# A change to a kernel

A Trainium2 kernel in raw Bass. Each change is traced through the code before it is run; then its result is given, and at the end why.

## The inputs

From the reference program:

~~~python
D_MODEL = 2048
BATCH = 1
SEQ = 256
DEPTH = 1
DEC_BATCH = 8
DEC_SEQ = 1
PAST_LEN = 256
PAGE_SIZE = 128
RWKV_HEADS = 16
RWKV_HEAD_DIM = 64
D_RWKV = RWKV_HEADS * RWKV_HEAD_DIM
D_DECAY_LORA = 64
D_ICLR_LORA = 64
D_GATE_LORA = 160
D_RWKV_PROJ = 3 * D_RWKV + D_DECAY_LORA + D_ICLR_LORA + D_GATE_LORA
RWKV_LN_EPS = 64e-5
ATT_HEAD_DIM = 64
ATT_GROUPS = ((128, 1), (512, 4), (2048, 16))
HEADS_PER_GROUP = 4
ATT_HEADS = HEADS_PER_GROUP * len(ATT_GROUPS)
D_ATT = ATT_HEADS * ATT_HEAD_DIM
ROPE_THETA = 10000.0
D_FF = 5632
N_IN = D_RWKV_PROJ + 3 * D_ATT + 2 * D_MODEL
NORM_EPS = 1e-6
NEG_INF = -1e30
kernel_name = "hybrid_rwkv7_dilated_attn_macaron_step"
~~~

The reference program's inputs, by name, type and shape:

~~~text
x_prompt: float32 [1, 256, 2048]
x_sample: float32 [8, 1, 2048]
state_rwkv_shift: float32 [1, 8, 3360]
state_rwkv_wkv: float32 [1, 8, 16, 64, 64]
cache_att_w128: float32 [1, 8, 128, 2, 4, 64]
cache_att_w512: float32 [1, 8, 256, 2, 4, 64]
cache_att_w2048: float32 [1, 8, 256, 2, 4, 64]
ffn1_norm: float32 [1, 2048]
ffn1_w_in: float32 [1, 2048, 11264]
ffn1_w_out: float32 [1, 5632, 2048]
mix_norm: float32 [1, 2048]
w_in: float32 [1, 2048, 9760]
b_gate: float32 [1, 4096]
rwkv_mu: float32 [1, 3360]
rwkv_w0: float32 [1, 1024]
rwkv_w2: float32 [1, 64, 1024]
rwkv_a0: float32 [1, 1024]
rwkv_a2: float32 [1, 64, 1024]
rwkv_g2: float32 [1, 160, 1024]
rwkv_k_k: float32 [1, 1024]
rwkv_k_a: float32 [1, 1024]
rwkv_r_k: float32 [1, 16, 64]
rwkv_ln_w: float32 [1, 1024]
rwkv_ln_b: float32 [1, 1024]
w_branch_rwkv: float32 [1, 1024, 2048]
attn_q_norm: float32 [1, 64]
attn_k_norm: float32 [1, 64]
w_branch_attn: float32 [1, 768, 2048]
w_out: float32 [1, 2048, 2048]
ffn2_norm: float32 [1, 2048]
ffn2_w_in: float32 [1, 2048, 11264]
ffn2_w_out: float32 [1, 5632, 2048]
~~~

## The kernel

This version passes the check below. Parts that the changes do not touch are left out, as marked.

~~~python
from contextlib import ExitStack
import numpy as np
import concourse.bass as bass
from concourse import mybir
F32 = mybir.dt.float32
F32R = mybir.dt.float32r
ACT = mybir.ActivationFunctionType
ALU = mybir.AluOpType
AX = mybir.AxisListType
P = 128
SEQ, DEC = 256, 8
T = SEQ + DEC
# ... lines 13 to 18 left out
HEADS, HD = 16, 64
D_RW = HEADS * HD
# ... lines 21 to 23 left out
A_HEADS, HPG = 12, 4
D_AT = A_HEADS * HD
AT = D_AT // P
GROUPS = ((128, 1), (512, 4), (2048, 16))
# ... lines 28 to 33 stand in the diff
SST_TILE = 24
SBUF_LO, MIX_AT = 16512, 131136
EPS = 1e-6
LN_EPS = 64e-5
DECAY = float(np.exp(-0.5))
SCALE = HD ** -0.5
# ... lines 40 to 49 left out
for f in (1, 2):
    part = []
    for q, kt in enumerate(FFN_PARTS):
        part += [(f"ffn{f}_in{q}", 2 * kt, DT), (f"ffn{f}_out{q}", DT, kt)]
    PHASES += part if f == 2 else part + [
        ("lora", 3, DT), ("qkv", 3 * AT, DT), ("rkv", 3 * RT, DT), ("gates", 2 * DT, DT),
        ("bb", DT, AT), ("ba", DT, RT), ("out", DT, DT)]
# ... lines 57 to 65 left out
def constants():
# ... lines 67 to 69 left out
    c["blocks"] = np.kron(np.eye(2), np.ones((HD, HD)))
# ... lines 71 to 98 left out
        for q0, keys in ((0, P), (P, SEQ)):
# ... lines 100 to 104 left out
CAT, at = {}, 0
# ... lines 106 to 112 left out
PAR, at = {}, 0
# ... lines 114 to 117 left out
KEYS = (P, C, C // 4)
KOFF = (0, P, P + C)
NKEYS = sum(KEYS)
ROWS = 32 * (HPG - 1) + DEC
SOFF = [at + g for g, at in enumerate(KOFF)]
# ... lines 123 to 141 left out
def build(nc, ins, outs, side, xs):
    with ExitStack() as ctx:
        at_free, at_mix, tile = [SBUF_LO], MIX_AT, 4 * T
        def put(name, at, shape, dt=F32):
            return nc.alloc_sbuf_tensor_at(name, [P] + shape, dt, offset=at)
        def sb(name, shape, dt=F32):
            at = at_free[0]
            at_free[0] = at + -(-4 * int(np.prod(shape[1:])) // 32) * 32
            return put(name, at, shape[1:], dt)
# ... lines 151 to 155 left out
        at_x = at_free[0]
# ... lines 157 to 184 left out
        def split_hi(u, i, n):
# ... lines 186 to 188 left out
            act.activation(whi[:, u % RING, 0:n], raw[:, u % RING, 0:n], ACT.Copy).then_inc(hi_done, 1)
# ... lines 190 to 199 left out
        def products(name, n, i, parts, before=None, quarters=(0, 1, 2, 3)):
# ... lines 201 to 206 left out
            for q in quarters:
# ... lines 208 to 210 left out
                for c in range(h // 2, h) if q % 2 else range(h // 2):
                    bank, k, kt, xhi, xlo = tiles[q // 2 * h + c]
# ... lines 213 to 217 left out
                    mm = pe.matmul(bank[:, 0:T], lo, xhi[:, k], start=False, stop=(k == kt - 1))
                if q % 2:
                    mm.then_inc(half_done, 1)
# ... lines 221 to 232 left out
        def h_act(r, n, i=0):
            m = n + BODY * i
            act.activation(hhi[:, m], x[:, m], ACT.Copy, scale=gained(r, n, i)).then_inc(hhi_done, 1)
# ... lines 236 to 245 left out
        def x_squares_dve():
            for q in range(1, 4):
                dve.wait_ge(xsq_done, q + 1)
                dve.tensor_tensor(sq[:, 0:4], sq[:, 0:4], sq[:, 4 * q:4 * q + 4], ALU.add)
                dve.drain()
            dve.tensor_tensor(sq[:, 0:2], sq[:, 0:2], sq[:, 2:4], ALU.add)
            dve.drain()
            dve.tensor_tensor(acc, sq[:, 0], sq[:, 1], ALU.add).then_inc(xsum_done, 1)
        def squares(gp, r):
            for n in range(DT):
# ... lines 256 to 260 left out
                else:
# ... lines 262 to 265 left out
                    gp.tensor_tensor(acc, acc, sqt, ALU.add).then_inc(ssum_done, 1)
# ... lines 267 to 274 left out
        def root_act(r):
            act.wait_ge(ss_done, r + 1)
            act.activation(rstd[:], banks[7][:, 0:T], ACT.Sqrt, scale=1.0 / D, bias=eps[:, 0:1]).then_inc(root_done, 1)
        def rstd_dve(r):
            dve.wait_ge(root_done, r + 1)
            dve.reciprocal(rstd[:], rstd[:])
            dve.drain()
# ... lines 282 to 323 left out
        def ffn_dve(f, r):
            for q in range(len(FFN_PARTS)):
# ... lines 326 to 328 left out
                def hidden(n, i):
# ... lines 330 to 336 left out
                    elif n == 0 and r == 0:
                        x_squares_dve()
                def leave(n, i):
# ... lines 340 to 344 left out
                    else:
                        dve.wait_ge(silu_done, pairs + j + 1 + 2 * i)
                        dve.tensor_tensor(silu[:, slot], silu[:, slot], rstd[:], ALU.mult)
                        dve.drain()
                        block_done(dve, name, n, i)
                        dve.tensor_tensor(prod[:, slot], silu[:, slot], result(name, n)[:, 0:T], ALU.mult).then_inc(evac, 1)
                        dve.drain()
                        dve.tensor_copy(mhi[:, m], prod[:, slot])
                        dve.drain()
                        dve.tensor_tensor(mlo[:, m], prod[:, slot], mhi[:, m].bitcast(F32), ALU.subtract).then_inc(mid_done, 1)
                def add(n, i):
# ... lines 356 to 358 left out
                    dve.scalar_tensor_tensor(x[:, m], result(out, n)[:, 0:T], 0.5, x[:, m], ALU.mult,
                                             ALU.add).then_inc(evac, 1)
                    if last:
                        dve.drain()
                        h_dve(r + 1, n, i)
                walk(dve, name, hidden, BODY if first else 0)
                walk(dve, out, add)
        cst = sb("cst", [P, COS0])
        par = sb("par", [P, NPAR])
        stg = sb("stg", [P, 2, T])
        last = sb("last", [P, 3 * RT + 3, DEC + 1])
        nka = sb("nka", [P, RT])
# ... lines 371 to 378 stand in the diff
        iclr = rkv[:, 3 * RT:]
        kkey = put("kkey", at_mix + 32 * tile, [RT, T])
        wlog = put("wlog", at_mix + 40 * tile, [RT, T])
        lora = put("lora", at_mix + 48 * tile, [3, T])
        at_d = at_mix + 51 * tile
        qkv = put("qkv", at_d, [3 * AT, T])
        ob = qkv[:, 0:AT]
        cossin = put("cossin", at_d + 31296, [2, T])
        qn = put("qn", at_d + 33408, [4, T])
        w2a2 = put("w2a2", at_d + 37632, [D_RW])
        qs = put("qs", at_d + 41728, [2, T])
        kca = put("kca", at_x, [DEC, 2 * NSCORE])
        vca = [put("vca0", at_mix + 8 * tile, [DEC // 2, 3, HPG * HD]), put("vca1", at_d + 19008, [DEC // 2, 3, HPG * HD])]
        qd = put("qd", at_x + 13504, [AT, DEC * DEC])
        pd = put("pd", at_x, [3, HPG, 32])
        vrow = put("vrow", at_x + 3072, [3, P])[0:ROWS]
        ss = put("ss", at_d + 34464, [NSCORE])[0:ROWS]
        smx = put("smx", at_d + 37856, [3])[0:ROWS]
        kvs = put("kvs", at_d + 37888, [AT, SEQ])[0:DEC]
# ... lines 398 to 407 stand in the diff
        ab, ak = mat("ab", at_d, 2 * C), mat("ak", at_d + 4096, 2 * C)
        tm, qm, state = mat("tm", at_d + 8192), mat("qm", at_d + 10240), mat("state", at_d + 12288)
        vt, bt, kt_ = mat("vt", at_d + 14336), mat("bt", at_d + 16384), mat("kt", at_d + 18432)
        m1 = mat("m1", at_d + 20480)
        zm = [mat("zm0", at_mix + 40 * tile), mat("zm1", at_mix + 40 * tile + 2048)]
        w1, um = mat("w1", at_mix + 40 * tile + 4096), mat("um", at_mix + 40 * tile + 6144)
        sst = put("sst", at_d + 25600, [PAIRS, DEC, HD])
        wdec = put("wdec", at_d + 44032, [PAIRS, DEC])
        st = put("st", at_d + 41984, [DEC, HD])
        gates = put("gates", at_d, [2 * DT, T])
        oah = put("oah", at_d + 33792, [RT, T], F32R)
        oal = put("oal", at_mix + 32 * tile, [RT, T], F32R)
        g2a, g2b = put("g2a", at_x + 12672, [D_RW]), put("g2b", at_mix + 40 * tile, [D_RW])
        gn = put("gn", at_mix + 40 * tile + 4096, [2, T])
        mghi, mglo = put("mghi", at_mix, [DT, T], F32R), put("mglo", at_mix + DT * tile, [DT, T], F32R)
        mg = put("mg", at_d + 42240, [2, T])
        def cc(name, lo=0, n=None):
            at, width = CAT[name]
            return cst[:, at + lo:at + (width if n is None else lo + n)]
        def bcast(ap2, n):
            return ap2.unsqueeze(2).to_broadcast([P, ap2.shape[1], n])
        def over(ap2, a):
            return ap2.unsqueeze(1).to_broadcast([P, a, ap2.shape[1]])
# ... lines 431 to 433 left out
        A4 = banks[AUX:AUX + 4]
        def half(p):
            return slice(HD * p, HD * p + HD)
        def by_head(bank):
            return bank[:].rearrange("p (j n) -> p j n", n=C)
# ... lines 439 to 450 left out
        score_pe, score_out, max_done, exp_done, sum_done, prob_done, prob_pe, prob_out, value_pe, value_out, ob_done = map(sem, (
            "score_pe", "score_out", "max_done", "exp_done", "sum_done", "prob_done", "prob_pe", "prob_out", "value_pe", "value_out",
            "ob_done"))
        kk_sq, kk_ss, kk_root, kk_done, cum_done, decay_done, prep, ob_high = map(sem, (
            "kk_sq", "kk_ss", "kk_root", "kk_done", "cum_done", "decay_done", "prep", "ob_high"))
# ... lines 456 to 477 left out
        def mix_pool(gp):
# ... lines 479 to 491 left out
            for q in range(4):
                evicted(gp, *(("lora", 0), ("lora", 1), ("lora", 2), ("qkv", 0))[q])
                gp.dma_start(xs[:, 4 * q:4 * q + 4], x[:, 4 * q:4 * q + 4]).then_inc(x_out, 16)
            gp.wait_ge(x_out, 64)
            for q in range(4):
                evicted(gp, "qkv", 2 + 2 * q)
                gp.dma_start(kca[:, 2 * q:2 * q + 2], ins["kcache"][:, 2 * q:2 * q + 2]).then_inc(cache_in, 16)
            for h in range(2):
                evicted(gp, "qkv", 10 + 2 * h)
# ... lines 501 to 503 left out
            gp.wait_ge(q_add, 2 * AT)
            evicted(gp, "qkv", 3 * AT - 1)
            gp.dma_start(outs["pkv"], qkv[:, AT:3 * AT, 0:SEQ]).then_inc(pkv_out, 16)
            gp.wait_ge(u_act, 1)
            for g in range(3):
                gp.dma_start(outs[f"skv{g}"][:, KOUT[g] - 1].rearrange("b (s f) -> b s f", s=2), kvs[:, g::3]
                             ).then_inc(kvs_out, 16)
            gp.wait_ge(kvs_out, 48)
# ... lines 512 to 518 stand in the diff
                gp.dma_start(sst[:, 2 * q:2 * q + 2], ins["swkv"][:, 2 * q:2 * q + 2]).then_inc(sst_in[q], 16)
            gp.wait_ge(shift_v, 3 * RT + 3)
            gp.dma_start(outs["last"], last[:]).then_inc(mixst, 16)
            for n in range(SPILL):
# ... lines 523 to 546 left out
        def act_shift(m, dst, mu):
            act.wait_ge(evac, BANKS + m[0] + 1)
            act.activation(last[:, mu], pst[:, m[1] % 2, SEQ - 1:T], ACT.Copy)
            act.activation(dst, pst[:, m[1] % 2], ACT.Copy, scale=nmu[:, mu:mu + 1]).then_inc(shift_a, 1)
        def mix_act():
# ... lines 552 to 557 left out
            for n in range(3 * AT):
                hi("qkv", n, 0)
                if n == 0:
                    act.wait_ge(shift_v, 3)
                    act.activation(lora[0:HD, 0], lora[0:HD, 0], ACT.Tanh)
                    act.activation(lora[:, 1:3], lora[:, 1:3], ACT.Sigmoid).then_inc(lora_act, 1)
                if 2 <= n <= 5:
                    for k in range(4 * (n - 2), 4 * (n - 1)):
                        act.wait_ge(lora_pe, k + 1)
                        dst, bias = (wlog, "w0") if k % 2 == 0 else (iclr, "a0")
                        act.activation(dst[:, k // 2], A4[k % 4][:, 0:T], ACT.Sigmoid, bias=pp(bias, k // 2, 1)
                                       ).then_inc(lora_out, 1)
                if 4 <= n < 4 + 2 * AT:
                    t = n - 4
                    evicted(act, "qkv", t)
                    if t >= 4:
                        act.wait_ge(q_nrm, t - 3)
                    act.activation(qn[:, t % 4], qkv[:, t], ACT.Square).then_inc(q_sq, 1)
                hi("qkv", n, 1)
                if n >= 6:
                    q_sqrt(n - 6)
            for m in range(3 * RT):
                hi("rkv", m, 0)
                if 3 <= m < 3 + RT:
# ... lines 582 to 588 stand in the diff
                if 2 <= m < 2 + RT:
                    t = m - 2
                    act.wait_ge(shift_v, 3 + t + 1)
                    act.activation(kkey[:, t], K_[:, t], ACT.Square, scale=pp("kk", t, 1)).then_inc(kk_sq, 1)
                    if t >= 3:
# ... lines 594 to 600 stand in the diff
                    act.wait_ge(q_add, 2 * AT)
                    for g in range(3):
                        ins_ = act.activation(new_keys(g), qkv[:, AT + 2 * g:AT + 2 * g + 2, SEQ:T], ACT.Copy)
                    ins_.then_inc(key_in, 1)
                    act.wait_ge(u_pe, 1)
                    for q in range(3):
                        ins_ = act.activation(kvs[:, 2 * q:2 * q + 2], A4[1 + q][0:DEC, :].rearrange("b (t p) -> b t p", p=SEQ),
                                              ACT.Copy)
                    ins_.then_inc(u_act, 1)
                elif m == 4:
                    act.wait_ge(u_vec, 2)
                    act.activation(ss, A4[1][0:ROWS, 0:NSCORE], ACT.Exp, scale=SCALE, bias=smx[:, 1:2], accum_out=smx[:, 2:3])
                    act.drain()
                    act.sem_inc(u_act, 1)
                elif m == 5:
                    act.wait_ge(u_pe, 3)
                    act.activation(vrow, A4[2][0:ROWS, 0:3 * P].rearrange("p (g n) -> p g n", n=P), ACT.Copy)
                    for g, nk in enumerate(KEYS):
                        for p in range(2):
                            ins_ = act.activation(
                                pd[0:nk, g, :, 4 * p:4 * p + 28:9],
                                A4[1][0:nk, g * P:g * P + P].rearrange("p (c n) -> p c n", n=32)[:, :, 4 * p:4 * p + 4], ACT.Copy)
                    ins_.then_inc(u_act, 1)
                elif m == 8:
                    act.wait_ge(vtok_pe, 1)
                    for q in range(3):
# ... lines 627 to 637 stand in the diff
                    act.activation(obh[:], ob, ACT.Copy).then_inc(ob_high, 1)
                if m == 11:
                    act.activation(wdec[:], wlog[:, :, SEQ:T], ACT.Exp, scale=-DECAY)
                if m in SUMS_AT:
# ... lines 642 to 647 left out
            for c in range(NCH):
# ... lines 649 to 651 left out
                act.activation(vt[:], by_head(A4[2]), ACT.Copy)
                act.activation(bt[:], by_head(A4[3]), ACT.Copy).then_inc(vb_out, 1)
                hi("gates", b, 1)
                for lv in range(1, 6):
                    act.wait_ge(m1_pe, 5 * c + lv)
                    act.activation(m1[:], by_head(A4[0]), ACT.Copy).then_inc(m1_out, 1)
                    hi("gates", b + (1 + lv) // 2, (1 + lv) % 2)
                    if lv == 1:
                        act.wait_ge(kt_pe, c + 1)
                        act.activation(kt_[:], by_head(A4[3]), ACT.Copy).then_inc(kt_out, 1)
                act.wait_ge(w1_pe, c + 1)
                act.activation(w1[:], by_head(A4[2]), ACT.Copy).then_inc(w1_out, 1)
                act.wait_ge(um_pe, c + 1)
                act.activation(um[:], by_head(A4[0]), ACT.Copy).then_inc(um_out, 1)
                hi("gates", b + 3, 1)
            for f in range(TAIL):
# ... lines 668 to 675 left out
                if 1 <= f <= RT:
                    act.wait_ge(var_pe, f)
                    act.activation(gn[:, (f - 1) % 2], A4[1][:, 0:T], ACT.Sqrt, bias=eps[:, 1:2]).then_inc(std_done, 1)
                if 2 <= f <= 1 + RT:
                    t = f - 2
                    act.wait_ge(aff_in, t + 1)
                    act.activation(kkey[:, t], kkey[:, t], ACT.Identity, scale=pp("lnw", t, 1), bias=pp("lnb", t, 1)
# ... lines 683 to 689 left out
            def opened(m):
                act.activation(gates[:, m], gates[:, m], ACT.Sigmoid,
                               bias=par[:, bass.ds(PAR["bg"][0] + m, 1)]).then_inc(gate_done, 1)
            def high(m, slot):
                act.wait_ge(mg_done, m + 1)
                act.activation(mghi[:, m], mg[:, slot], ACT.Copy).then_inc(mg_high, 1)
# ... lines 696 to 707 left out
            walk(act, "out", residual)
        def rkv_shift(m):
            mu = (m + RT) if m < RT else (m - RT if m < 2 * RT else m)
            act_shift((FIRST["rkv"] + m, m), rkv[:, m], mu)
# ... lines 712 to 743 stand in the diff
        def mixed(k, n, dst, mu):
            res = pst[:, n % 2]
            dve.wait_ge(shift_a, k)
            dve.scalar_tensor_tensor(dst[:, 1:SEQ], res[:, 0:SEQ - 1], pp("mu", mu, 1), dst[:, 1:SEQ], ALU.mult, ALU.add)
            dve.scalar_tensor_tensor(dst[:, SEQ:T], shiftt[:, mu], pp("mu", mu, 1), dst[:, SEQ:T], ALU.mult, ALU.add
# ... lines 749 to 752 left out
        def mix_dve():
            dve.wait_ge(par_in, 32)
            dve.tensor_scalar(nmu[:], pp("mu"), -1.0, 1.0, ALU.mult, ALU.add)
            dve.tensor_scalar(nka[:], pp("ka"), -1.0, 1.0, ALU.mult, ALU.add).then_inc(pre_done, 1)
            for n in range(3):
# ... lines 758 to 761 left out
                if n == 2:
                    for bank in (1, 2):
                        dve.memset(A4[bank][:, T:], 0.0)
                    dve.drain()
                mixed(n + 1, n, lora[:, n], 3 * RT + n)
            dve.wait_ge(rope_in, 16)
            for n in range(3 * AT):
                lo("qkv", n, 0)
# ... lines 770 to 773 left out
                lo("qkv", n, 1)
# ... lines 775 to 779 left out
            for m in range(3 * RT):
                lo("rkv", m, 0)
                if m == 0:
                    qkv_out(3 * AT - 1)
                else:
                    out_of_psum("rkv", m - 1)
                if m < 2:
                    rotated(2 * AT - 2 + m)
                if m == 0:
                    dve.memset(qd[:], 0.0)
                    dve.drain()
                    for p in range(2):
                        ins_ = dve.tensor_copy(
# ... lines 793 to 802 stand in the diff
                    removal_key(REMOVAL_AT[m])
                lo("rkv", m, 1)
                if m:
                    rkv_mixed(m - 1)
                if m in SUMS_AT:
                    decays(SUMS_AT[m])
                if m == 3:
                    dve.wait_ge(u_pe, 2)
                    dve.tensor_reduce(smx[:, 0:1], A4[1][0:ROWS, 0:NSCORE], AX.X, ALU.max)
                    dve.drain()
                    dve.tensor_scalar(smx[:, 1:2], smx[:, 0:1], -SCALE, None, ALU.mult).then_inc(u_vec, 1)
                    dve.memset(pd[:], 0.0)
                elif m == 4:
                    dve.wait_ge(u_act, 2)
                    dve.reciprocal(smx[:, 2:3], smx[:, 2:3])
                    dve.drain()
                    dve.tensor_scalar(ss, ss, smx[:, 2:3], None, ALU.mult).then_inc(u_vec, 1)
                elif m == 6:
                    dve.wait_ge(u_pe, 4)
                    for g in range(3):
                        new = SOFF[g] + KEYS[g]
                        ins_ = dve.scalar_tensor_tensor(vrow[:, g], vrow[:, g], ss[:, new:new + 1],
                                                        A4[1][0:ROWS, g * P:g * P + P], ALU.mult, ALU.add)
                    ins_.then_inc(u_vec, 1)
                elif m == 7:
                    dve.wait_ge(u_pe, 5)
                    for p in range(2):
                        ins_ = dve.tensor_copy(
# ... lines 831 to 839 stand in the diff
            for n in range(SPILL0):
                lo("gates", n, 0)
                if n == 0:
                    out_of_psum("rkv", 3 * RT - 1)
# ... lines 844 to 878 left out
            def merge_a(n, i):
# ... lines 880 to 886 left out
                dve.drain()
                dve.tensor_tensor(mg[:, n % 2], gates[:, m], gates[:, DT + m], ALU.add).then_inc(mg_done, 1)
# ... lines 889 to 894 left out
            def add(n, i):
# ... lines 896 to 898 left out
                dve.tensor_tensor(x[:, m], x[:, m], result("out", n)[:, 0:T], ALU.add).then_inc(evac, 1)
                dve.drain()
# ... lines 901 to 905 left out
        def qkv_out(n):
            block_done(dve, "qkv", n, 0)
            dve.tensor_tensor(qkv[:, n], result("qkv", n)[:, 0:T], rstd[:], ALU.mult).then_inc(evac, 1)
        def q_normed(t):
            dve.wait_ge(q_root, t + 1)
            dve.reciprocal(qn[:, t % 4], qn[:, t % 4])
            dve.drain()
            dve.scalar_tensor_tensor(qkv[:, t], qkv[:, t], pp("qn" if t < AT else "kn"), qn[:, t % 4], ALU.mult, ALU.mult
                                     ).then_inc(q_nrm, 1)
        def rotated(t):
            dve.wait_ge(q_rot, t + 1)
            dve.tensor_tensor(qs[:, t % 2], cossin[:, 1], A4[2 + t % 2][:, 0:T], ALU.mult).then_inc(q_sin, 1)
            dve.tensor_tensor(qkv[:, t], qkv[:, t], cossin[:, 0], ALU.mult)
            dve.drain()
            dve.tensor_tensor(qkv[:, t], qkv[:, t], qs[:, t % 2], ALU.add).then_inc(q_add, 1)
        def removal_key(t):
            r = kkey[:, t]
            dve.drain()
            dve.wait_ge(kk_root, t + 1)
            dve.tensor_scalar(r, r, 1e-12, None, ALU.max)
            dve.drain()
            dve.reciprocal(r, r)
            dve.drain()
            dve.scalar_tensor_tensor(r, K_[:, t], pp("kk", t, 1), r, ALU.mult, ALU.mult)
            dve.drain()
            dve.tensor_tensor(K_[:, t], K_[:, t], fk[:, t % 3], ALU.mult).then_inc(kk_done, 1)
            dve.tensor_tensor(iclr[:, t], iclr[:, t], r, ALU.mult)
        def decays(t):
            if t == 0:
                dve.memset(fall[:, :, 0:1], 1.0)
            dve.drain()
            dve.tensor_tensor_scan(cum[:], cc("carry"), wlog[:, t], 0.0, ALU.mult, ALU.add).then_inc(cum_done, 1)
        def decayed(t):
            dve.wait_ge(decay_done, t + 1)
            chunks = lambda buf: buf[:, t, 0:SEQ].rearrange("p (c n) -> p c n", n=C)
            dve.scalar_tensor_tensor(chunks(kkey), chunks(kkey), -1.0, fall[:, :, 0:C], ALU.mult, ALU.mult)
            dve.tensor_tensor(chunks(R_), chunks(R_), fall[:, :, 1:], ALU.mult)
            dve.tensor_copy(pend[:, t], fall[:, :, C])
            dve.drain()
# ... lines 945 to 964 stand in the diff
            dve.tensor_tensor(stg[:, n % 2], result("gates", n)[:, 0:T], rstd[:], ALU.mult).then_inc(evac, 1)
        def to_gates(n):
            if n == SST_TILE:
                dve.wait_ge(swkv_out, 16)
            block_done(dve, "gates", n, 0)
            dve.tensor_tensor(gates[:, n], result("gates", n)[:, 0:T], rstd[:], ALU.mult).then_inc(evac, 1)
        def zm_of(lv):
            dve.tensor_tensor(zm[lv % 2][:], ab[:, :, 0:C], over(cc(f"join{lv}"), PAIRS), ALU.mult)
        def chunk_dve(c):
            b = SPILL0 + 4 * c
            cols = slice(c * C, c * C + C)
            dve.wait_ge(tq_pe, c + 1)
            dve.tensor_tensor(tm[:], by_head(A4[2]), over(cc("join0t"), PAIRS), ALU.mult)
            dve.tensor_tensor(qm[:], by_head(A4[3]), over(cc("join0"), PAIRS), ALU.mult).then_inc(tq_out, 1)
            dve.wait_ge(aa_pe, c + 1)
            dve.tensor_tensor(ab[:, :, 0:C], by_head(A4[0]), over(cc("causal", 0, C), PAIRS), ALU.mult)
            dve.tensor_tensor(ak[:, :, 0:C], by_head(A4[1]), over(cc("causal", 0, C), PAIRS), ALU.mult).then_inc(aa_out, 1)
            dve.drain()
            zm_of(1)
            dve.tensor_tensor(tm[:], tm[:], over(cc("ident64"), PAIRS), ALU.add).then_inc(tm_done, 1)
            dve.tensor_tensor(qm[:], qm[:], over(cc("ident64"), PAIRS), ALU.add).then_inc(qm_done, 1)
# ... lines 986 to 990 left out
            dve.tensor_tensor(ab[:, :, C:], by_head(A4[0]), over(cc("causal", C, C), PAIRS), ALU.mult)
            dve.tensor_tensor(ak[:, :, C:], by_head(A4[1]), over(cc("causal", C, C), PAIRS), ALU.mult).then_inc(ar_out, 1)
# ... lines 993 to 996 left out
            for lv in range(1, 6):
                if lv == 3:
                    sample_v(2 * c)
                elif lv in (2, 4):
                    sample_u(2 * c + (lv - 2) // 2)
                dve.wait_ge(add_pe, 5 * c + lv)
                if lv < 5:
                    dve.tensor_tensor(tm[:], tm[:], by_head(A4[2]), ALU.add).then_inc(tm_done, 1)
                dve.tensor_tensor(qm[:], qm[:], by_head(A4[1]), ALU.add).then_inc(qm_done, 1)
# ... lines 1006 to 1023 left out
            dve.tensor_tensor(state[:], state[:], by_head(A4[2]), ALU.add).then_inc(st_out, 1)
            dve.drain()
            if c == NCH - 1:
                dve.tensor_tensor(state[:], state[:], bcast(pend[:, :, c], C), ALU.mult).then_inc(state_done, 1)
        def sample_read(j, bank):
            dve.wait_ge(sy_pe, j + 1)
            dve.tensor_copy(kkey[:, j, SEQ:T], A4[bank][:, 0:DEC]).then_inc(sy_out, 1)
        def sample_u(j):
            dve.drain()
# ... lines 1033 to 1036 left out
            dve.drain()
            dve.tensor_tensor(sst[:, j], sst[:, j], st[:], ALU.subtract)
        def sample_v(j):
            dve.drain()
# ... lines 1041 to 1043 left out
            dve.drain()
            dve.tensor_tensor(sst[:, j], sst[:, j], st[:], ALU.add).then_inc(pair_done, 1)
# ... lines 1046 to 1053 left out
        def normed(t):
            dve.wait_ge(std_done, t + 1)
            dve.reciprocal(gn[:, t % 2], gn[:, t % 2])
            dve.drain()
            dve.tensor_tensor(kkey[:, t], kkey[:, t], gn[:, t % 2], ALU.mult).then_inc(aff_in, 1)
        def gated_out(t):
            dve.wait_ge(aff_done, t + 1)
            dve.tensor_tensor(kkey[:, t], kkey[:, t], V_[:, t], ALU.add)
            dve.drain()
            dve.wait_ge(g_pe, t + 1)
            dve.tensor_tensor(kkey[:, t], kkey[:, t], A4[3][:, 0:T], ALU.mult).then_inc(g_out, 1)
            dve.drain()
# ... lines 1066 to 1068 left out
            dve.drain()
            dve.tensor_tensor(oal[:, t], kkey[:, t], oah[:, t].bitcast(F32), ALU.subtract).then_inc(oa_done, 1)
        def stream(name, hi, lo, before=None):
            walk(pe, name, lambda n, i: products(name, n, i, [(result(name, n), KT_OF[FIRST[name]], hi, lo)],
                                                 before if n == 0 else None))
        def head(j, p, bank, lhs, rhs, frm=0, to=0, first=None, last=None):
# ... lines 1075 to 1085 left out
        def ident(j, p):
# ... lines 1087 to 1089 left out
        def mix_pe():
# ... lines 1091 to 1094 left out
            for n in range(3 * AT):
                block_pe("qkv", n, (0, 1))
# ... lines 1097 to 1100 left out
                block_pe("qkv", n, (2, 3))
                if 2 <= n <= 4:
                    low_rank(n - 1)
                if 5 <= n < 5 + 2 * AT:
# ... lines 1105 to 1109 left out
                    pe.matmul(A4[t % 2][:, 0:T], cc("blocks"), qn[:, t % 4], start=True, stop=True).then_inc(q_ss, 1)
                if n >= 7:
                    rotate(n - 7)
            for m in range(3 * RT):
                block_pe("rkv", m, (0, 1))
                if m == 0:
                    rotate(2 * AT - 1)
                elif m == 2:
                    new_rows()
                elif m == 3:
                    sample_scores()
                elif m == 4:
                    new_values()
                elif m == 5:
                    sample_columns()
                elif m == 6:
                    sample_values()
                elif m == 7:
# ... lines 1128 to 1140 stand in the diff
                    pe.wait_ge(kk_sq, t + 1)
                    if t == 0:
                        pe.wait_ge(q_root, 2 * AT)
                    elif KK_FREE[t]:
                        pe.wait_ge(kk_root, KK_FREE[t])
                    pe.matmul(A4[KK_BANK[t]][:, 0:T], cc("blocks"), kkey[:, t], start=True, stop=True).then_inc(kk_ss, 1)
# ... lines 1147 to 1150 left out
            for f in range(TAIL):
# ... lines 1152 to 1157 left out
                elif f == 2:
                    pe.wait_ge(late_in, 32)
                if f < RT:
                    if f:
                        pe.wait_ge(cen_done, f)
                    pe.matmul(A4[0][:, 0:T], cc("blocks64"), kkey[:, f], start=True, stop=True).then_inc(mean_pe, 1)
# ... lines 1164 to 1166 left out
                    pe.matmul(A4[2][:, 0:T], cc("blocks"), R_[:, f], start=True, stop=True).then_inc(bonus_pe, 1)
                if 1 <= f <= RT:
# ... lines 1169 to 1171 left out
                    pe.matmul(A4[1][:, 0:T], cc("blocks64"), gn[:, (f - 1) % 2], start=True, stop=True).then_inc(var_pe, 1)
                if 2 <= f <= 1 + RT:
# ... lines 1174 to 1176 left out
                    col = slice(t * P, t * P + P)
                    pe.matmul(A4[3][:, 0:T], g2a[:, col], lora[:, 1], start=True, stop=False)
                    pe.matmul(A4[3][:, 0:T], g2b[:, col], lora[:, 2], start=False, stop=True).then_inc(g_pe, 1)
# ... lines 1180 to 1194 left out
        def rotate(t):
# ... lines 1196 to 1198 left out
            pe.matmul(A4[2 + t % 2][:, 0:T], cc("rot"), qkv[:, t], start=True, stop=True).then_inc(q_rot, 1)
        def new_rows():
            pe.wait_ge(q_add, 2 * AT)
            evicted(pe, "qkv", 3 * AT - 1)
            pe.wait_ge(q_root, 2 * AT)
            for t in range(2 * AT):
                mm = pe.transpose(A4[1 + t // 4][0:DEC, t % 4 * P:t % 4 * P + P], qkv[:, AT + t, SEQ:T], cc("ident"))
            mm.then_inc(u_pe, 1)
        def sample_scores():
# ... lines 1208 to 1210 left out
            for g in range(3):
                n = KEYS[g] + 1
                for low in range(4):
                    for c in range(4):
                        j, b = 2 * g + c // 2, 4 * (c % 2) + low
                        at = 2 * SOFF[g] + c // 2 * n
                        mm = pe.matmul(A4[1][32 * c:32 * c + DEC, SOFF[g]:SOFF[g] + n], qd[:, j, b * DEC:(b + 1) * DEC],
                                       kca[:, b, at:at + n], start=(g == 0 and low == 0), stop=(g == 2 and low == 3))
            mm.then_inc(u_pe, 1)
        def new_values():
            for g in range(3):
                for c in range(4):
                    pe.matmul(A4[2][32 * c:32 * c + DEC, g * P:g * P + P], cc("half_of", c % 2 * DEC, DEC)[0:DEC],
                              kvs[:, 3 + g, c // 2 * P:c // 2 * P + P], start=(g == 0), stop=(g == 2))
        def sample_columns():
            pe.wait_ge(u_vec, 3)
            for g in range(3):
                mm = pe.transpose(A4[1][0:KEYS[g], g * P:g * P + ROWS], ss[:, SOFF[g]:SOFF[g] + KEYS[g]],
                                  cc("ident")[0:ROWS, 0:ROWS])
            mm.then_inc(u_pe, 1)
        def sample_values():
            pe.wait_ge(u_act, 3)
            for g, nk in enumerate(KEYS):
                for low in range(4):
                    for c in range(4):
                        q, b = c // 2, 4 * (c % 2) + low
                        mm = pe.matmul(A4[1][32 * c:32 * c + DEC, g * P:g * P + P], pd[0:nk, g, c, low * DEC:(low + 1) * DEC],
                                       vca[b // 4][0:nk, b % 4, g, q * P:q * P + P],
                                       start=(g == 0 and low == 0), stop=(g == 2 and low == 3))
            mm.then_inc(u_pe, 1)
        def sample_back():
            pe.wait_ge(u_vec, 4)
            for g in range(3):
                mm = pe.transpose(A4[1][:, g * P:g * P + ROWS], vrow[:, g], cc("ident")[0:ROWS, 0:ROWS])
            mm.then_inc(u_pe, 1)
        def value_rows():
            pe.wait_ge(u_vec, 5)
            for q in range(2):
                for t in range(AT):
# ... lines 1250 to 1297 stand in the diff
            per_head((2, a_, b_), (3, b_, a_, 0, 1))[1].then_inc(tq_pe, 1)
            if c:
                pe.wait_ge(um_out, c)
                pe.wait_ge(y_out, c)
# ... lines 1302 to 1306 left out
            per_head((0, b_, r_), (2, v_, ident, 0, 1))
            ar, tr = per_head((1, k_, r_, 0, 1), (3, b_, ident))
# ... lines 1309 to 1311 left out
            for lv in range(1, 6):
# ... lines 1313 to 1322 left out
                elif lv == 1:
                    per_head(m1_of)[0].then_inc(m1_pe, 1)
                elif lv == 2:
# ... lines 1326 to 1332 left out
                elif lv == 3:
# ... lines 1334 to 1354 left out
                else:
                    pe.wait_ge(state_done, c + 1)
                    add, w = per_head(add_q, (2, a_, part(state), 0, 1, False, True))
                    add.then_inc(add_pe, 1)
# ... lines 1359 to 1363 left out
                elif lv == 1:
                    per_head((3, k_, ident, 0, 1))[0].then_inc(kt_pe, 1)
# ... lines 1366 to 1384 left out
        def read(j, bank, col=0):
# ... lines 1386 to 1549 left out
~~~

## The check

Each version is built for the chip and then run in the instruction-level simulator with its race detector on. The run must end, and the outputs must be finite and agree with the reference within bounds. A version can fail by a data race, a semaphore race, a deadlock, NaN or inf, wrong values, a read of memory that it has not written, or a refusal by the build. The simulator fills memory that was never written with NaN and refuses most reads of bytes that still belong to an earlier tile.

## Change 1, to the kernel above

~~~diff
--- before.py
+++ after.py
@@ -28,6 +28,7 @@
 PAST = 256
 C = 64
 NCH = SEQ // C
+ROUNDS = 3
 SPILL0 = 2
 SPILL = SPILL0 + 4 * NCH
 TAIL = 2 * (D // P) - SPILL
@@ -371,8 +372,8 @@
         nmu = sb("nmu", [P, 3 * RT + 3])
         shiftt = sb("shiftt", [P, 3 * RT + 3, DEC])
         pend = sb("pend", [P, PAIRS, NCH])
-        mx, nmx = sb("mx", [P, 2]), sb("nmx", [P, 2])
-        ls, rl = sb("ls", [P, 2]), sb("rl", [P, 2])
+        mx, nmx = sb("mx", [P, HPG]), sb("nmx", [P, HPG])
+        ls, rl = sb("ls", [P, HPG]), sb("rl", [P, HPG])
         assert at_free[0] <= at_mix
         rkv = put("rkv", at_mix, [4 * RT, T])
         K_, R_, V_ = rkv[:, 0:RT], rkv[:, RT:2 * RT], rkv[:, 2 * RT:3 * RT]
@@ -398,10 +399,10 @@
         fk = put("fk", at_d + 31296, [3, T])
         cum, grow = put("cum", at_x + 12672, [T]), put("grow", at_x + 12672 + tile, [SEQ])
         fall = put("fall", at_x + 12672 + 2 * tile, [NCH, C + 1])
-        sc = put("sc", at_d + 19008, [3, P + SEQ])
-        vtok = put("vtok", at_d + 23616, [2, D_AT])
+        sc = put("sc", at_d + 19008, [3 * HPG, P])
+        vtok = put("vtok", at_d + 25152, [2, D_AT])
         amask = put("amask", at_d + 34464, [3, P + SEQ])
-        pt = put("pt", at_d + 39072, [3, P + SEQ])
+        pt = put("pt", at_x, [3 * HPG, P])
         obh = put("obh", at_x, [AT, T], F32R)
         obl = put("obl", at_x + 6 * tile, [AT, T], F32R)
         mat = lambda name, at, w=C: put(name, at, [PAIRS, w])
@@ -512,7 +513,7 @@
             gp.wait_ge(u_vec, 4)
             gp.dma_start(amask[:], ins["consts"][:, MASK0:].rearrange("p (g n) -> p g n", g=3)).then_inc(amask_in, 16)
             gp.wait_ge(kk_done, RT)
-            gp.wait_ge(value_pe, HPG)
+            gp.wait_ge(value_pe, ROUNDS)
             for q in range(4):
                 if q:
                     gp.wait_ge(half_done, 2 * (FIRST["rkv"] + 3 * RT - 1) + 1 + q)
@@ -582,7 +583,7 @@
                     t = m - 3
                     act.wait_ge(kk_ss, t + 1)
                     act.activation(kkey[:, t], A4[KK_BANK[t]][:, 0:T], ACT.Sqrt).then_inc(kk_root, 1)
-                if 11 <= m <= 20 and m % 3 == 2:
+                if 11 <= m <= 17 and m % 3 == 2:
                     exp_act(m // 3 - 3)
                 if m:
                     rkv_shift(m - 1)
@@ -594,7 +595,7 @@
                         act.wait_ge(kk_done, t - 2)
                     act.activation(fk[:, t % 3], iclr[:, t], ACT.Identity, scale=pp("ka", t, 1), bias=nka[:, t:t + 1])
                 hi("rkv", m, 1)
-                if 11 <= m <= 20 and m % 3 == 2:
+                if 11 <= m <= 17 and m % 3 == 2:
                     scaled(m // 3 - 3)
                 if m == 2:
                     act.wait_ge(cache_in, 160)
@@ -627,11 +628,11 @@
                         ins_ = act.activation(vtok[:].rearrange("p q n -> p (q n)")[:, 512 * q:512 * q + 512], A4[1 + q][:],
                                               ACT.Copy)
                     ins_.then_inc(vtok_done, 1)
-                for hh in range(HPG):
-                    if m == 12 + 3 * hh:
-                        probs_act(hh)
-                    elif m == 14 + 3 * hh:
-                        values_act(hh)
+                for rnd in range(ROUNDS):
+                    if m == 12 + 3 * rnd:
+                        probs_act(rnd)
+                    elif m == 14 + 3 * rnd:
+                        values_act(rnd)
                 if m == 3 * RT - 1:
                     act.wait_ge(u_vec, 5)
                     act.drain()
@@ -712,32 +713,39 @@
         def q_sqrt(t):
             act.wait_ge(q_ss, t + 1)
             act.activation(qn[:, t % 4], A4[t % 2][:, 0:T], ACT.Sqrt, scale=1.0 / HD, bias=eps[:, 0:1]).then_inc(q_root, 1)
-        def exp_act(hh):
-            act.wait_ge(max_done, hh + 1)
-            act.activation(sc[:, :, 0:P], sc[:, :, 0:P], ACT.Exp, bias=nmx[:, 0:1], accum_out=ls[:, 0:1])
-            act.activation(sc[:, :, P:], sc[:, :, P:], ACT.Exp, bias=nmx[:, 1:2], accum_out=ls[:, 1:2])
+        def heads_of(rnd):
+            return (2 * rnd, 2 * rnd + 1) if rnd < 2 else range(HPG)
+        def by_row(rnd):
+            return sc[:].rearrange("p i n -> p (i n)").rearrange("p (h n) -> p h n", h=len(heads_of(rnd)))
+        def exp_act(rnd):
+            act.wait_ge(max_done, rnd + 1)
+            for i in range(len(heads_of(rnd))):
+                act.activation(by_row(rnd)[:, i], by_row(rnd)[:, i], ACT.Exp, bias=nmx[:, i:i + 1], accum_out=ls[:, i:i + 1])
             act.drain()
             act.sem_inc(exp_done, 1)
-        def scaled(hh):
-            act.wait_ge(sum_done, hh + 1)
-            act.activation(sc[:, :, 0:P], sc[:, :, 0:P], ACT.Copy, scale=rl[:, 0:1])
-            act.activation(sc[:, :, P:], sc[:, :, P:], ACT.Copy, scale=rl[:, 1:2]).then_inc(prob_done, 1)
+        def scaled(rnd):
+            act.wait_ge(sum_done, rnd + 1)
+            for i in range(len(heads_of(rnd))):
+                ins_ = act.activation(by_row(rnd)[:, i], by_row(rnd)[:, i], ACT.Copy, scale=rl[:, i:i + 1])
+            ins_.then_inc(prob_done, 1)
         def decay_act(t):
             act.wait_ge(cum_done, t + 1)
             act.activation(fall[:, :, 1:], cum[:, 0:SEQ].rearrange("p (c n) -> p c n", n=C), ACT.Exp, scale=-DECAY)
             act.activation(grow[:], cum[:, 0:SEQ], ACT.Exp, scale=DECAY).then_inc(decay_done, 1)
-        def probs_act(hh):
-            act.wait_ge(prob_pe, hh + 1)
-            for g in range(3):
-                ins_ = act.activation(pt[:, g], A4[g][:, 0:P + SEQ], ACT.Copy)
+        def probs_act(rnd):
+            act.wait_ge(prob_pe, rnd + 1)
+            for q in range(3):
+                ins_ = act.activation(pt[:, 4 * q:4 * q + 4], A4[q][:].rearrange("p (i n) -> p i n", n=P), ACT.Copy)
             ins_.then_inc(prob_out, 1)
-        def values_act(hh):
-            act.wait_ge(value_pe, hh + 1)
-            for g in range(3):
-                j, p = divmod(g * HPG + hh, 2)
-                bank, col = ((3, 0), (3, SEQ), (0, 0))[g]
-                ins_ = act.activation(ob[half(p), j, 0:SEQ], A4[bank][half(p), col:col + SEQ], ACT.Copy)
-            ins_.then_inc(value_out, 1)
+        def values_act(rnd):
+            act.wait_ge(value_pe, rnd + 1)
+            if rnd < 2:
+                act.activation(ob[:, rnd::2, P:SEQ], A4[3][:, 0:3 * P].rearrange("p (i n) -> p i n", n=P), ACT.Copy
+                               ).then_inc(value_out, 1)
+            else:
+                act.activation(ob[:, 0:4, 0:P], A4[3][:].rearrange("p (i n) -> p i n", n=P), ACT.Copy)
+                act.activation(ob[:, 4:6, 0:P], A4[0][:, 0:2 * P].rearrange("p (i n) -> p i n", n=P), ACT.Copy
+                               ).then_inc(value_out, 1)
         def out_of_psum(name, n):
             block_done(dve, name, n, 0)
             dve.tensor_tensor(pst[:, n % 2], result(name, n)[:, 0:T], rstd[:], ALU.mult).then_inc(evac, 1)
@@ -793,10 +801,11 @@
                             qd[half(p)].rearrange("p j (h n) -> p j h n", n=32)[:, :, :, 4 * p:4 * p + 28:9],
                             qkv[half(p), 0:AT, SEQ:T].rearrange("p j (h l) -> p j h l", l=4))
                     ins_.then_inc(u_vec, 1)
-                for hh in range(HPG):
-                    if m == 11 + 3 * hh:
-                        dve.wait_ge(exp_done, hh + 1)
-                        dve.reciprocal(rl[:], ls[:]).then_inc(sum_done, 1)
+                for rnd in range(ROUNDS):
+                    if m == 11 + 3 * rnd:
+                        n = len(heads_of(rnd))
+                        dve.wait_ge(exp_done, rnd + 1)
+                        dve.reciprocal(rl[:, 0:n], ls[:, 0:n]).then_inc(sum_done, 1)
                 if m in DECAYED_AT:
                     decayed(DECAYED_AT[m])
                 if m in REMOVAL_AT:
@@ -831,9 +840,9 @@
                             ob[half(p), :, SEQ:T].rearrange("p j (h l) -> p j h l", l=4),
                             A4[1][half(p), 0:3 * P].rearrange("p (j h n) -> p j h n", h=2, n=32)[:, :, :, 4 * p:4 * p + 4])
                     ins_.then_inc(u_vec, 1)
-                for hh in range(HPG):
-                    if m == 10 + 3 * hh:
-                        masked(hh)
+                for rnd in range(ROUNDS):
+                    if m == 10 + 3 * rnd:
+                        masked(rnd)
                 if m == 3 * RT - 1:
                     dve.wait_ge(ob_high, 1)
                     dve.tensor_tensor(obl[:], ob, obh[:].bitcast(F32), ALU.subtract).then_inc(ob_done, 1)
@@ -945,20 +954,20 @@
             both = rkv[:, t::3 * RT, 0:SEQ]
             dve.tensor_tensor(both, both, grow[:].unsqueeze(1).to_broadcast([P, 2, SEQ]), ALU.mult
                               ).then_inc(prep, 1)
-        def masked(hh):
+        def masked(rnd):
+            n = len(heads_of(rnd))
+            keys = slice(P, P + SEQ) if rnd < 2 else slice(0, P)
             dve.wait_ge(amask_in, 16)
-            dve.wait_ge(score_pe, hh + 1)
-            dve.scalar_tensor_tensor(sc[:, :, 0:P], A4[0][:, 0:3 * P].rearrange("p (g n) -> p g n", g=3), SCALE,
-                                     amask[:, :, 0:P], ALU.mult, ALU.add)
-            dve.scalar_tensor_tensor(sc[:, 0:2, P:], A4[1][:].rearrange("p (g n) -> p g n", g=2), SCALE,
-                                     amask[:, 0:2, P:], ALU.mult, ALU.add)
-            dve.scalar_tensor_tensor(sc[:, 2, P:], A4[2][:, 0:SEQ], SCALE, amask[:, 2, P:], ALU.mult, ALU.add
-                                     ).then_inc(score_out, 1)
-            dve.drain()
-            dve.tensor_reduce(mx[:, 0:1], sc[:, :, 0:P], AX.XY, ALU.max)
-            dve.tensor_reduce(mx[:, 1:2], sc[:, :, P:], AX.XY, ALU.max)
-            dve.drain()
-            dve.tensor_scalar(nmx[:], mx[:], -1.0, None, ALU.mult).then_inc(max_done, 1)
+            dve.wait_ge(score_pe, rnd + 1)
+            for g in range(3):
+                ins_ = dve.scalar_tensor_tensor(
+                    by_row(rnd).rearrange("p h (g n) -> p h g n", g=3)[:, :, g], A4[g][:].rearrange("p (h n) -> p h n", h=n),
+                    SCALE, over(amask[:, g, keys], n), ALU.mult, ALU.add)
+            ins_.then_inc(score_out, 1)
+            dve.drain()
+            dve.tensor_reduce(mx[:, 0:n], by_row(rnd), AX.X, ALU.max)
+            dve.drain()
+            dve.tensor_scalar(nmx[:, 0:n], mx[:, 0:n], -1.0, None, ALU.mult).then_inc(max_done, 1)
         def to_spill(n):
             block_done(dve, "gates", n, 0)
             dve.wait_ge(stg_free, n + 1)
@@ -1128,13 +1137,13 @@
                     sample_back()
                 elif m == 8:
                     value_rows()
-                for hh in range(HPG):
-                    if m == 10 + 3 * hh:
-                        scores(hh)
-                    elif m == 12 + 3 * hh:
-                        probs(hh)
-                    elif m == 14 + 3 * hh:
-                        values(hh)
+                for rnd in range(ROUNDS):
+                    if m == 10 + 3 * rnd:
+                        scores(rnd)
+                    elif m == 12 + 3 * rnd:
+                        probs(rnd)
+                    elif m == 14 + 3 * rnd:
+                        values(rnd)
                 block_pe("rkv", m, (2, 3))
                 if 2 <= m < 2 + RT:
                     t = m - 2
@@ -1250,48 +1259,52 @@
                     bank, col = divmod((q * AT + t) * P, 512)
                     mm = pe.transpose(A4[1 + bank][:, col:col + P], qkv[:, 2 * AT + t, q * P:q * P + P], cc("ident"))
             mm.then_inc(vtok_pe, 1)
-        def scores(hh):
-            if hh == 0:
+        def scores(rnd):
+            if rnd == 0:
                 pe.wait_ge(vtok_done, 1)
                 pe.wait_ge(kk_root, RT)
             else:
-                pe.wait_ge(prob_out, hh)
-                if hh > 1:
-                    pe.wait_ge(value_out, hh - 1)
-            heads = [divmod(g * HPG + hh, 2) for g in range(3)]
-            for g, (j, p) in enumerate(heads):
-                pe.matmul(A4[0][:, g * P:g * P + P], qkv[half(p), j, 0:P], qkv[half(p), AT + j, 0:P], start=True, stop=True)
-            for g, (j, p) in enumerate(heads):
-                mm = pe.matmul(A4[1 + g // 2][:, g % 2 * SEQ:g % 2 * SEQ + SEQ], qkv[half(p), j, P:SEQ],
-                               qkv[half(p), AT + j, 0:SEQ], start=True, stop=True)
+                pe.wait_ge(prob_out, rnd)
+            heads, queries = heads_of(rnd), slice(P, SEQ) if rnd < 2 else slice(0, P)
+            nk = SEQ if rnd < 2 else P
+            for pair in range(len(heads) // 2):
+                for k in range(6):
+                    p, g = k % 2, k % 3
+                    i = 2 * pair + p
+                    j = (g * HPG + heads[i]) // 2
+                    mm = pe.matmul(A4[g][:, i * nk:i * nk + nk], qkv[half(p), j, queries], qkv[half(p), AT + j, 0:nk],
+                                   start=True, stop=True)
             mm.then_inc(score_pe, 1)
-        def probs(hh):
-            pe.wait_ge(prob_done, hh + 1)
-            if hh:
-                pe.wait_ge(value_out, hh)
-            for g in range(3):
-                for k in range(3):
-                    mm = pe.transpose(A4[g][:, k * P:k * P + P], sc[:, g, k * P:k * P + P], cc("ident"))
+        def probs(rnd):
+            pe.wait_ge(prob_done, rnd + 1)
+            for k in range(3 * HPG):
+                mm = pe.transpose(A4[k // 4][:, k % 4 * P:k % 4 * P + P], sc[:, k], cc("ident"))
             mm.then_inc(prob_pe, 1)
-        def values(hh):
-            pe.wait_ge(prob_out, hh + 1)
-            if hh + 1 < HPG:
-                pe.wait_ge(score_out, hh + 2)
-            for g in range(3):
-                j, p = divmod(g * HPG + hh, 2)
-                bank, col = ((3, 0), (3, SEQ), (0, 0))[g]
-                v = slice(j * P + HD * p, j * P + HD * p + HD)
-                pe.matmul(A4[bank][half(p), col:col + P], vtok[:, 0, v], pt[:, g, 0:P], start=True, stop=True)
-                later = A4[bank][half(p), col + P:col + SEQ]
-                pe.matmul(later, vtok[:, 0, v], pt[:, g, P:SEQ], start=True, stop=False)
-                mm = pe.matmul(later, vtok[:, 1, v], pt[:, g, SEQ:], start=False, stop=True)
+        def values(rnd):
+            pe.wait_ge(prob_out, rnd + 1)
+            if rnd:
+                pe.wait_ge(value_out, rnd)
+            def columns(j, p):
+                return slice(j * P + HD * p, j * P + HD * p + HD)
+            if rnd < 2:
+                for g in range(3):
+                    for k in range(2):
+                        for p in range(2):
+                            mm = pe.matmul(A4[3][half(p), g * P:g * P + P], vtok[:, k, columns(2 * g + rnd, p)],
+                                           pt[:, (3 * p + g) * 2 + k], start=(k == 0), stop=(k == 1))
+            else:
+                for j in range(AT):
+                    bank, col = divmod(j * P, 512)
+                    for p in range(2):
+                        mm = pe.matmul(A4[(3, 0)[bank]][half(p), col:col + P], vtok[:, 0, columns(j, p)],
+                                       pt[:, (j % 2 * 2 + p) * 3 + j // 2], start=True, stop=True)
             mm.then_inc(value_pe, 1)
         def chunk_pe(c):
             b = SPILL0 + 4 * c
             at = c * C
             a_, r_, b_, k_, v_ = (part(buf, at) for buf in (kkey, R_, iclr, K_, V_))
             pe.wait_ge(prep, RT)
-            pe.wait_ge(value_out, HPG)
+            pe.wait_ge(value_out, ROUNDS)
             if c:
                 pe.wait_ge(st_out, c)
                 pe.wait_ge(sv_out, 2 * c)
~~~

### Trace

1. Hunks in order.
 - `ROUNDS = 3` is new.
 - `mx, nmx, ls, rl` widen from 2 to HPG = 4 columns.
 - `sc` becomes [12, 128] at at_d+19008, `vtok` moves to at_d+25152, and `pt` becomes [12, 128] at at_x.
 - Pool waits `value_pe` ROUNDS.
 - ACT gates become `11 <= m <= 17`, with probs/values loops over rounds.
 - `exp_act`, `scaled`, `probs_act`, `values_act` are rewritten.
 - DVE: reciprocal on n columns, `masked` per round.
 - PE: `scores`, `probs`, `values` are rewritten; `chunk_pe` waits `value_out` ROUNDS.

2. Space at at_d. tile = 4·264 = 1056. `sc` is 12·128·4 = 6144 bytes, 19008..25152. `vtok` is 2·768·4 = 6144, 25152..31296. `fk` starts at 31296 and is 3168 long, to 34464. `amask` is 3·384·4 = 4608, 34464..39072. `kvs` at 37888 and `ss`, `smx` were already under amask, whose DMA waits `u_vec` 4. The old `vtok` was 23616..29760, so the new bytes are 29760..31296. `qkv` runs 18·1056 = 19008 from at_d, so sc begins right at its end. `vca1` at 19008 has 4·3·256·4 = 12288 bytes, to 31296, exactly sc plus vtok. `cossin` starts at 31296. No new tenant is overlapped beyond vca1.

3. Does vtok overwrite vca1 early? ACT writes vtok at m == 8 after `vtok_pe` 1. `value_rows` waits `u_vec` 5. That increment follows `u_pe` 5, made by `sample_back`, after `sample_values` on PE, the reader of vca1. Old vtok also sat inside vca1. It closes. For sc, `masked(0)` at m=10 waits `score_pe` 1, behind `vtok_done`. It closes.

4. `pt` at at_x is 6144 bytes, at_x..+6144. Tenants: `kca` at at_x (8·2·NSCORE·4), `pd` at at_x (3·4·32·4 = 1536), `vrow` at +3072 of 1536 bytes (to 4608), `obh` at at_x (6336), `obl` at +6336, `qd` at +13504, `cum` at +12672. pt is written by `probs_act(0)` at m=12, after `prob_pe` 1. pd is read by sample_values and vrow by sample_back, both ahead of `u_vec` 5; kca is read by sample_scores. All precede the chain `u_vec` 5 → vtok_pe → vtok_done → score_pe → prob_pe. Closed.

5. Does obh, also at at_x, overwrite pt while PE still reads it? At m = 23, `3 * RT - 1`, ACT writes `obh[:]` after `act.wait_ge(u_vec, 5)` and `act.drain()`. The last values round is rnd 2, with `values_act(2)` at m = 14+6 = 20, which waits `value_pe` 3. That increment sits on the last matmul reading pt, and PE matmuls complete in order. ACT at m=23 is after this on the same queue. Closed. The first pt write in each later round: `probs_act(1)` at m=15 waits `prob_pe` 2, incremented by transposes after values(0) on PE? In PE, values(0) is at m=14 and probs(1) at m=15, so the reads precede in queue order. Closed. For rnd 2, probs at 18 and values(1) at 17. Closed.

6. Do other buffers share at_x in that window? `x` was spilled by Pool to `xs`; at_x holds x, and kca loads after `x_out`. `cum`, `grow`, `fall` begin at 12672, above 6144. `g2a` at +12672 too. The old obh covered 0..6336 from m=23, so any tenant before it is kca, pd or vrow. The Pool lines left out, 501 to 503, load vca and are at other addresses. kca's DMA completion is covered by `cache_in` 160 at ACT m=2. Nothing printed reloads at_x between. Pool does load after `value_pe` ROUNDS into sst at at_d+25600, inside the new vtok (25152..31296). sst is 8·8·64·4 = 16384, to 41984, over fk and amask as well. vtok readers end with `value_pe` 3; amask's last reader `masked(2)` precedes value_pe 3 through max_done, exp_done, sum_done, prob_done, prob_pe. fk is covered by `kk_done` RT. Closed. The old pt at 39072..43680 is gone.

7. Schedule of rounds. PE scores at m = 10, 13, 16; probs at 12, 15, 18; values at 14, 17, 20. DVE masked at 10, 13, 16 and reciprocal at 11, 14, 17. ACT exp_act at m = 11, 14, 17 → m//3−3 = 0, 1, 2; the gate `<= 17` gives exactly three; scaled likewise. probs_act at 12, 15, 18; values_act at 14, 17, 20. Counts: every semaphore reaches 3. `value_out` 3 in chunk_pe and `value_pe` 3 in Pool match.

8. Deadlock test on PE–ACT–DVE order. PE scores(1) at m=13 waits `prob_out` 1 from ACT m=12, whose `prob_pe` 1 is PE m=12. PE values(1) at 17 waits `value_out` 1, from ACT m=14, needing value_pe 1 of PE m=14. PE probs(0) at m=12 waits `prob_done` 1, from ACT scaled at m=11, which waits `sum_done` 1 at DVE m=11, which waits `exp_done` at ACT m=11 before `rkv_shift(10)`; exp_act waits max_done from DVE m=10. DVE `masked(0)` at m=10 comes after `rkv_mixed(9)`, and ACT at m=11 waits nothing later. Slots unchanged from the passing schedule. Closed.

9. Bank use, rounds 0 and 1. scores(rnd): heads 2, nk=256; A4[g] columns i·256 for i in 0,1. k=0..5: (p,g) = (0,0),(1,1),(0,2),(1,0),(0,1),(1,2): all six pairs. Round 2: heads 4, nk=128, pairs 0 and 1: i = 0..3 in each of three banks, 512 columns. j = (4g+heads[i])//2: rnd 0 gives 2g for both i, with p = i, since heads 0,1. rnd 1: heads 2,3 → 2g+1. rnd 2: i=2 → 2g+1, p 0. Correct head parity.

10. Row-tile hazard. Consecutive matmuls alternate p, so their contraction partitions are 0..63 and 64..127, i.e. different row tiles, and both outputs cover 128 partitions. The Trainium skill's PSUM page says two TensorE writes from different row tiles into one bank × quadrant raise a collision. Do neighbours share a bank? Sequence of banks g: 0,1,2,0,1,2 with p: 0,1,0,1,0,1. Adjacent matmuls have different banks. Same-bank writes are k=0 (p0) and k=3 (p1), with k=1 (p1) and k=2 (p0) between. k=3 runs on row tile 64..127, the same as k=1, so it starts after k=1; k=2 is on the tile of k=0 and starts after it. MATMULs start and end in program order, and k=2 must stream on rows 0..63 only after k=0 has streamed; k=3 starts no earlier than k=2. So k=3 writes after k=0. The pair boundary in round 2: pair 0 k=5 (p1,g2), pair 1 k=0 (p0,g0); bank 0 last used by k=3 (p1), with k=4 (p0) and k=5 (p1) between. The same argument closes it. Old order instead used p by head (hh fixed: one p per round), so the interleave is deliberate.

11. values: K=128, M=64, output half(p). For rnd<2, start at k==0 into A4[3][half(p), g·128..]. Order k, p: (k0,p0),(k0,p1),(k1,p0),(k1,p1). start clears bits over bank 3 × quadrants of that half only. Half p0's group k0..k1 closes for g before g+1 opens on that half; p1's start touches quadrants 2,3 only. Accumulation is safe. Full K means one row tile; column tiles may share a bank.

12. pt index. Round 0/1 sc layout [12,128] flat = h·768 + g·256 + key: index block = (3h+g)·2 + k: matches `(3 * p + g) * 2 + k` with h=p. Round 2: h·384 + g·128: block 3h+g; h = j%2·2+p, g = j//2: head = 2j+p = 4g+h. Correct. V block for k = first 128 keys/last: vtok[:, k]. columns(2g+rnd, p) correct.

13. masked: sc viewed "p h (g n) -> p h g n"[:, :, g] gives [P, n, 256] or [P, 4, 128]; A4[g] viewed with h=n gives [P,2,256] or [P,4,128]. `over(amask[:, g, keys], n)` uses keys 128..384 or 0..128: mask built by q0 0 with P keys then q0 P with SEQ keys, matching. One PSUM input, two SBUF-class tensors: amask is SBUF, both start at partition 0. `over` uses ap2.shape[1] = 256, or 128 in round 2. Max merges all three groups, as before: AX.XY over g and n, now X over 768 (384 in round 2); [P,n,768] or [P,n,384] to [P,n] fits.

14. exp_act accumulates ls[:, i]; rl = 1/ls, n columns; scaled scales row i. exp_act's drain plus `sem_inc` stands as before. `ls[:, 0:n]` reads only written columns: 2 in rounds 0/1, 4 in round 2. Fine.

15. sc reuse: `masked(1)` overwrites sc at DVE m=13 while PE probs(0) reads sc. masked(1) waits score_pe 2, behind PE's m=12 transposes. Closed. nmx/mx: masked(1) rewrites nmx after ACT's exp(0), ordered by exp_done 1 at DVE m=11. ls: exp_act(1) writes after DVE's reciprocal by max_done 2. rl: DVE m=14 after exp_done 2, and scaled(0) read before on ACT. Closed.

16. PSUM reuse. probs(rnd) overwrites A4[0..2], dropping `value_out`; readers of scores: masked, ordered by prob_done ← max_done. scores(1) overwrites A4[0..2] after prob_out 1. values(0), values(1) write only bank 3; values(1) waits value_out 1. values(2) writes bank 3 and bank 0: waits prob_out 3 (bank 0 transposes read) and value_out 2. The dropped `score_out` wait guarded the next round's scores in bank 0 against the write of `values`; in round 2 no next exists. Is first use of bank 3 free of kk banks? KK_BANK uses: `scores(0)` waits kk_root RT = 8, all read. Closed, and values(0) follows.

17. Other users of A4 in m 10..23: value_rows used banks 1..3, read before vtok_done. SUMS/decays use SBUF. chunk_pe waits value_out 3. Bonus is in the tail. `probs` transposes write 12 blocks, k//4 banks, all 512 columns; probs_act reads A4[q] as 4 blocks into pt[:, 4q:4q+4]. Good.

18. values_act: `ob[:, rnd::2, P:SEQ]` with ob = qkv[:,0:6]: rnd 0 → 0,2,4; matches g·128. PSUM view [P,3,128]. rnd 2: ob[:,0:4,0:P] from bank 3, 4:6 from bank 0; matches divmod(j·128,512). Does ob overwrite queries still needed? ob aliases q. Round 0 writes columns 128..255 of tiles 0,2,4 at m=14, while scores(1) needs tiles 1,3,5 queries P:SEQ; scores(2) needs columns 0:P of all tiles, untouched until values_act(2). Keys lie in tiles 6..11. Correct. The order of scores(0)'s read before the write follows through value_pe.

19. The race detector on ob: values_act(1) at m=17 against scores(2) at m=16, which reads columns 0:128 only; disjoint. DVE's `obl` waits ob_high; ACT drains before obh. The sc exp is in place with no drain between rows, disjoint. scaled reads sc written by exp_act, with exp_act's drain. Fine.

20. Weighing. No access, count or index failed. The riskiest new access is the row-tile interleave of `scores`, where two row tiles write one bank; it is kept apart by `p, g = k % 2, k % 3`. Second is `pt` at at_x against pd, vrow, kca and obh, closed by the `u_vec` 5 chain and by `values_act(2)` before obh. The expected outcome is a pass, with residual doubt on bank conflicts.

Verdict before the run: it passes the check (chance of passing: 84 in 100).

### Result

The version failed with a data race.

~~~text
PsumBankConflict: PSUM bank conflict (core 0): PE WRITE(bank4) and the earlier PE WRITE(bank4) both use PSUM bank 4, partitions 0-31, and nothing orders them: the earlier instruction is PE instruction #8049 and engine PE is only synchronized with PE instructions through #8024. PSUM collision: two Tensor Engine matmuls from different row tiles (stationary operands at SBUF partitions 0 and 64, tiling mode 64x128) write the same PSUM bank quadrant (partitions 0-127 and 0-127) without ordering. The PE array runs different row tiles of one tiling mode concurrently; on trn2 this is NRT error 1004 (PSUM_COLLISION) at 4 or more fp32 columns per matmul and silently wrong sums at 1-2 columns.
Prior Instruction I-12060 :  PE Matmult wait:S[kk_root]>=8 out=[dt.float32@bank4_set:[[512, 128], [1, 256]]] in=[dt.float32@qkv_82_set+1584:[[4752, 64], [1, 256]], dt.float32@qkv_82_set+128:[[4752, 64], [1, 128]]] start_tensor_calc=True stop_tensor_calc=True tile_size=(64, 128) tile_position=(0, 0) 
Current Instruction I-12063 :  PE Matmult out=[dt.float32@bank4_set+256:[[512, 128], [1, 256]]] in=[dt.float32@qkv_82_set+305712:[[4752, 64], [1, 256]], dt.float32@qkv_82_set+304256:[[4752, 64], [1, 128]]] start_tensor_calc=True stop_tensor_calc=True tile_size=(64, 128) tile_position=(64, 0) 
~~~

## Trying a fix

I-12060 is `scores(0)` at k=0: the `kk_root` wait, rows 0-63, bank4 from column 0. I-12063 is k=3: rows 64-127 (64 * 4752 + 1584 = 305712), bank4 from column 256, i.e. `A4[0]`, g=0, i=1. The new `p, g = k % 2, k % 3` puts both row tiles into each bank of a round; formerly one p filled a round. Step 10 saw this hazard but closed it by queue order, which does not order row tiles; the message counts PE as synchronized only through #8024, before prior #8049. Banks 1 and 2 and round 2 repeat the slip. Three banks cannot split evenly by parity, so with these three banks a wait or an explicit drain must separate the p=0 writes from the p=1 writes. `score_pe` can carry it at two counts a round, leaving layouts alone. `values` uses all 128 rows and needs nothing.

~~~diff
--- before.py
+++ after.py
@@ -959,5 +959,5 @@
             keys = slice(P, P + SEQ) if rnd < 2 else slice(0, P)
             dve.wait_ge(amask_in, 16)
-            dve.wait_ge(score_pe, rnd + 1)
+            dve.wait_ge(score_pe, 2 * rnd + 2)
             for g in range(3):
                 ins_ = dve.scalar_tensor_tensor(
@@ -1268,12 +1268,13 @@
             heads, queries = heads_of(rnd), slice(P, SEQ) if rnd < 2 else slice(0, P)
             nk = SEQ if rnd < 2 else P
-            for pair in range(len(heads) // 2):
-                for k in range(6):
-                    p, g = k % 2, k % 3
-                    i = 2 * pair + p
-                    j = (g * HPG + heads[i]) // 2
-                    mm = pe.matmul(A4[g][:, i * nk:i * nk + nk], qkv[half(p), j, queries], qkv[half(p), AT + j, 0:nk],
-                                   start=True, stop=True)
-            mm.then_inc(score_pe, 1)
+            for p in range(2):
+                if p:
+                    pe.wait_ge(score_pe, 2 * rnd + 1)
+                for i in range(p, len(heads), 2):
+                    for g in range(3):
+                        j = (g * HPG + heads[i]) // 2
+                        mm = pe.matmul(A4[g][:, i * nk:i * nk + nk], qkv[half(p), j, queries], qkv[half(p), AT + j, 0:nk],
+                                       start=True, stop=True)
+                mm.then_inc(score_pe, 1)
         def probs(rnd):
             pe.wait_ge(prob_done, rnd + 1)
~~~

The last p=0 matmul now raises `score_pe`, and PE waits for it before any p=1 write, so the two row tiles are ordered in all three banks. `masked` waits for 2, 4 and 6; the next round's increments follow `prob_out`, hence that wait. PE waits only on its own earlier work, so no deadlock is added. The remaining risks are a left-out user of `score_pe` and a later fault in `probs`, `values` or `pt` that this stop hid. Chance of passing: 85 in 100.

The patched version passed the check.

The run confirms that a wait between the `p = 0` writes and the `p = 1` writes of a round clears the conflict in all three banks; the patched version was not run on a chip. It cures the fault but orders more than a bank needs: row tiles in different banks could still overlap, and that overlap is given up. Rounds, layouts and `values` stay as the change set them. That no left-out line depends on the old counts of `score_pe` rests on the passing check, not on the printed code.

## Why change 1 failed

The rule is in the Trainium skill's PSUM page: different row tiles may not access one bank at the same time, and software must order them. Disjoint columns do not help. Before the change each round had a single `p`, since `HPG` is even, and `prob_out` was waited between rounds.

A chip could meet the fault too: that page measured a collision error for writes from different row tiles into one bank and quadrant. This spacing of three matmuls was not run on a chip, and the page also says PSUM writes land in issue order.

The trace in hindsight. Step 10 went wrong. It met the right hazard and the very pair, "Same-bank writes are k=0 (p0) and k=3 (p1)", then closed it with "So k=3 writes after k=0". That took the distance between the two trips and the program order of matmuls for synchronization. The premise that `k = 2` holds `k = 3` back until `k = 0` has finished its writes is a timing inference. The Trainium skill's TensorE page states in-order start and end, but also that row tiles overlap with starts about 4 ns apart. The failing `scores` body has no wait between the six matmuls. Listing (bank, `p`) per trip decides it before the run.

The step's own remark that the old order used "one p per round" named the protection being removed, yet it was read as a sign of a deliberate interleave. Step 20's "No access, count or index failed" falls with it, and so does its claim that the interleave "is kept apart by `p, g = k % 2, k % 3`".

To carry over. When a change lets matmuls run on different row tiles of the array, list bank, quadrant and row tile for every trip. Two row tiles of one tiling mode that write one bank quadrant need a real wait or an explicit drain between them, or must be given separate banks or quadrants; matmuls in between do not count as a wait.
